# A change to a kernel

A Trainium2 kernel in raw Bass. Each change is traced through the code before it is run; then its result is given, and at the end why.

## The inputs

From the reference program:

~~~python
D_MODEL = 1024
BATCH = 1
SEQ = 512
DEPTH = 1
N_HEADS = 8
N_KV_HEADS = 2
HEAD_DIM = 64
GQA_GROUP = N_HEADS // N_KV_HEADS
ATTN_DIM = N_HEADS * HEAD_DIM
KV_DIM = N_KV_HEADS * HEAD_DIM
WINDOW = 128
ATTN_BLOCK = 128
ROT_DIM = HEAD_DIM // 4
ROPE_THETA = 500000.0
CONV_DIM = D_MODEL // 2
CONV_WIDTH = 3
SPLIT_SIZES = (ATTN_DIM, KV_DIM, KV_DIM, CONV_DIM, CONV_DIM, CONV_DIM, D_MODEL, D_MODEL)
PROJ_WIDTH = sum(SPLIT_SIZES)
SPLIT_POINTS = tuple(int(v) for v in np.cumsum(SPLIT_SIZES)[:-1])
N_GROUPS = 4
EXPERTS_PER_GROUP = 8
N_EXPERTS = N_GROUPS * EXPERTS_PER_GROUP
TOP_K = 2
D_FF_EXPERT = D_MODEL // 4
MOE_BLOCK = 128
NORM_EPS = 1e-6
MASK_VALUE = -1e30
DEPTH_2 = 2
ROPE_DIM = HEAD_DIM // 4
Q_BLOCK = 128
D_FF = 4 * D_MODEL
A_HEADS = 8
A_NOPE = HEAD_DIM - ROPE_DIM
A_KV_RANK = 256
IDX_HEADS = 8
IDX_DIM = 64
TOPK_MAX = 256
B_HEADS = 8
C_HEADS = 16
C_KV_GROUPS = 2
C_HPG = C_HEADS // C_KV_GROUPS
CMP_LEN = 32
CMP_STRIDE = 16
CMP_HIDDEN = 2 * HEAD_DIM
def setup_inputs(seed=0):
    out = dict(first_inputs(seed))
    for name, value in second_inputs(seed + 1).items():
        if name != "x":
            out[name + "_2"] = value
    return out
def setup_inputs(seed=0):
    import zlib
    import numpy as np
    out = dict(_drawn_inputs(seed))
    spreads = {}
    factors = {'q_norm_g': 6.533,
     'k_norm_g': 6.849,
     'attn_sink': 8.0,
     'b_router_group': 7.468,
     'b_router_expert': 4.617,
     'attn_norm_2': 3.842,
     'a_kv_norm_2': 8.0,
     'a_kidx_norm_2': 6.146,
     'c_b_gate_2': 18.426,
     'c_pe_k_2': 134.875,
     'c_pe_v_2': 188.552,
     'final_norm_2': 22.824,
     'mlp_norm_2': 4.717}
    for name, (base, spread) in spreads.items():
        noise = np.random.default_rng([zlib.crc32(name.encode()), seed]).standard_normal(out[name].shape)
        drawn = base * np.exp(spread * noise) if base else spread * noise
        out[name] = __import__('jax').numpy.asarray(drawn.astype(out[name].dtype))
    for name, factor in factors.items():
        out[name] = (out[name] * factor).astype(out[name].dtype)
    return out
~~~

## The kernel

This version passes the check below. Parts that the changes do not touch are left out, as marked.

~~~python
import concourse.bass as bass
from concourse import mybir
from concourse.alu_op_type import AluOpType as ALU
from contextlib import ExitStack
import numpy as np
F32 = mybir.dt.float32
F32R = mybir.dt.float32r
I32 = mybir.dt.int32
ACT = mybir.ActivationFunctionType
X = mybir.AxisListType.X
P = 128
T = 512
NT = T // P
# ... lines 14 to 16 left out
ROT = 8
EPS = 1e-6
NEG = -1e30
SCALE = HD ** -0.5
E = 32
G = 4
EG = E // G
# ... lines 24 to 30 stand in the diff
CMP_LEN, CMP_STRIDE = 32, 16
CMP_TURN, CMP_FIRST, CMP_SECOND = 2, 12, 36
KEEP = 128
RING = 3
BIG = 18900
SLOT = 4096
GELU_C = float((2 / np.pi) ** 0.5)
TAKEN = -3e38
# ... lines 39 to 45 stand in the diff
GAINS = {"norm1_g": 0, "norm2_g": 8, "attn0": 16, "mlp0": 24, "attn1": 32, "mlp1": 40}
NORMS = tuple(GAINS)
CONVW, CONVB = 48, 60
PAR = {}
# ... lines 50 to 55 left out
def constants():
    c = np.zeros((P, NCONST), np.float32)
    p, j = np.arange(P)[:, None], np.arange(P)[None, :]
    def put(name, a):
        c[:, CONST[name][0]:CONST[name][1]] = a
    put("ident", p == j)
    put("before", p < j)
    put("upto", np.concatenate([p <= j, np.ones((P, T - P), bool)], 1))
    band = np.zeros((P, 3 * P), np.float32)
    band[:, :P] = np.where(j >= p, 0, NEG)
    band[:, 2 * P:] = np.where(j <= p, 0, NEG)
    put("band", band)
    put("causal", np.concatenate([np.zeros((P, T - P)), np.where(j <= p, 0, NEG)], 1))
    t = (np.arange(NT)[None, :] * P + p)
    n = np.arange(32)
    ok = (n[None, None, :] * CMP_STRIDE + CMP_LEN - 1 <= t[:, :, None]) & (n < N_CMP)[None, None, :]
    put("cmp", np.where(ok, 0, NEG).reshape(P, -1))
    put("cmpok", t >= CMP_LEN - 1)
    inv = np.float32(500000.0) ** (-np.arange(0, 2 * ROT, 2, dtype=np.float32) / np.float32(2 * ROT))
# ... lines 75 to 81 stand in the diff
UP_JOBS, DOWN_JOBS = NF // EIGHTHS, 2 * NT
def mlp_steps():
    steps, job = [], 0
    order = [("up", 0)]
    for e in range(1, EIGHTHS):
        order += [("up", e), ("down", e - 1)]
    for kind, e in order + [("down", EIGHTHS - 1)]:
# ... lines 89 to 91 left out
MLP_STEPS = mlp_steps()
MLP_JOBS = EIGHTHS * (UP_JOBS + DOWN_JOBS)
JOBS, WIDTH = {}, {}
_at = 0
# ... lines 96 to 102 stand in the diff
               ("mlp0", MLP_JOBS - NT), ("tail4", NT + KD),
               ("nk", 2 * NT), ("nv", 2 * NT), ("nq", 4 * NT), ("turn_nk", 2), ("turn_nq", 8), ("cmp", 9),
               ("turn_o2", KD), ("no", 3 * NT), ("tail5", NT + KD), ("mlp1", MLP_JOBS)):
    JOBS[_n], WIDTH[_n] = _at, _w
# ... lines 107 to 126 left out
        for kind, e, first in MLP_STEPS:
# ... lines 128 to 141 left out
def moe_job(b, what):
    n = JOBS["moe"] + 5 * b
    last = b - (E - 2)
    if what == "turn":
        return n - 5 if b >= 2 else JOBS["moe"] + 2 * b
# ... lines 147 to 149 left out
def weight_plan(w):
# ... lines 151 to 155 left out
    def whole(name, src, last=None):
        plan.append((name, [(0, SLOT, SLOT // src.shape[1], 0, SLOT // src.shape[1], src)], last))
# ... lines 158 to 180 left out
        for kind, e, _ in MLP_STEPS:
# ... lines 182 to 189 left out
    for n, kind in enumerate("kv"):
# ... lines 191 to 196 left out
def build(nc, w, out):
    ctx = ExitStack()
    with ctx:
        address = {}
        free = [-(-nc.sbuf_base // 64) * 64]
        def sb(name, shape):
            address[name] = free[0]
            free[0] += -(-4 * int(np.prod(shape[1:])) // 32) * 32
            return nc.alloc_sbuf_tensor_at(name, shape, F32, offset=address[name])
        def over(name, shape, under, word):
            return nc.alloc_sbuf_tensor_at(name, shape, F32R, offset=address[under] + 4 * word)
        def sem(name):
# ... lines 209 to 215 stand in the diff
        ring = sb("ring", [P, RING, SLOT])
        big = sb("big", [P, BIG])
        scr = sb("scr", [P, 7, T])
        const = sb("const", [P, NCONST])
# ... lines 220 to 224 left out
        small = sb("small", [P, 512])
# ... lines 226 to 229 left out
        def cst(name):
            return const[:, CONST[name][0]:CONST[name][1]]
        def prm(name):
            return par[:, PAR[name][0]:PAR[name][1]]
        ident = cst("ident")
        upto = cst("upto")
        ones = upto[:, P:2 * P]
        earlier = cst("before")
        iota = cst("iota")
        cos4 = cst("cos").rearrange("p (t c) -> p t c", c=ROT)
        sin4 = cst("sin").rearrange("p (t c) -> p t c", c=ROT)
# ... lines 241 to 259 left out
        moe_parts = (("logit", 144), ("w1", 512), ("w2", 512), ("w3", 512), ("oh1", 128), ("oh2", 128), ("asg", 128),
                    ("rank", 128), ("cnt", 32), ("spill", 32), ("incl", 32), ("obase", 32), ("s", 256), ("xg", 2048),
                    ("xT", 2048), ("sg", 512), ("hid", 512), ("hidT", 512), ("y", 2048), ("picked", NT * D))
        a2 = carve(moe_parts)
# ... lines 264 to 278 left out
        proj_ready = sem("proj_ready")
        proj_evacuated = [sem(f"proj_evacuated{i}") for i in range(2)]
# ... lines 281 to 303 left out
        squared = sem("squared")
        hidden_hi = sem("hidden_hi")
        hidden_lo = sem("hidden_lo")
        logits_shifted = sem("logits_shifted")
# ... lines 308 to 318 stand in the diff
        silu_ready = sem("silu_ready")
        y_written = [sem(f"y_written{i}") for i in range(2)]
        spill_free = sem("spill_free")
        spill_arrived = sem("spill_arrived")
# ... lines 323 to 357 left out
        band, causal = cst("band"), cst("causal")
# ... lines 359 to 384 left out
        for h in range(8):
            for t in range(NT):
                r = 64 * (h % 2)
                n = (t + 1) * P
                items.append(dict(kind="fox", head=8 + h, t=t, n=n, blocks=list(range(t + 1)), mask=cmask(t),
                                  scores=[(bqT[r:r + 64, h // 2, t * P:(t + 1) * P], bkT[r:r + 64, h // 2, 0:n]),
                                          (ident[:, h:h + 1].broadcast_to([P, P]), ncum[:, 0:n])],
# ... lines 392 to 408 left out
        cmpmask = cst("cmp").rearrange("p (t n) -> p t n", t=NT)
        cmpok = cst("cmpok")
# ... lines 411 to 429 left out
                if n in ((11, 12, 13, 14), (1, 3, 5, 7))[c]:
                    cmp_item(1 - c, len(cmp_items) % NT)
        first_cmp = cmp_items[0]
        n_items = len(items)
# ... lines 434 to 444 stand in the diff
        qss = small[:, 192:232]
        negsink = small[:, 240:248]
# ... lines 447 to 452 stand in the diff
        ey = a2["y"].rearrange("p (b n) -> p b n", b=2)
        at_oh = sum(n for _, n in moe_parts[:[k for k, _ in moe_parts].index("oh1")])
        at = sum(n for _, n in moe_parts[:[k for k, _ in moe_parts].index("xg")])
        rows_of = [a2["picked"].rearrange("p (t n) -> p t n", t=NT),
# ... lines 457 to 460 left out
        asg = a2["asg"].rearrange("p (t n) -> p t n", t=NT)
        gexp, pexp = a2["w1"][:, 32:48], a2["s"][:, 24:28]
# ... lines 463 to 471 left out
        def heads(a, n):
            return a.unsqueeze(0).unsqueeze(0).broadcast_to([P, n, HD])
# ... lines 474 to 483 left out
        later_loads = [
# ... lines 485 to 487 left out
                 (prm("router_b")[:, G:G + E], everywhere(w["b_router_expert"][0])),
# ... lines 489 to 493 left out
                 (router_w3[:, :, G:G + E], w["w_router_expert"][0].rearrange("(k p) n -> p k n", p=P)),
# ... lines 495 to 512 left out
        def last_use(name, last):
            if isinstance(last, str):
                name, n = last.split("+")
                return proj_ready, JOBS[name] + int(n) + 1
# ... lines 517 to 519 left out
        def product(eng, n, i=0):
            eng.wait_ge(proj_ready, i * 10 + (n + 1))
        def copied(eng, n, i=0):
            eng.wait_ge(proj_evacuated[n % 2], i * 5 + (n // 2 + 1))
# ... lines 524 to 540 left out
        def shifted(n, dst, copy, eng):
            product(eng, n)
            copy(dst[0:HD, :], bank(n)[0:HD, :])
            copy(dst[HD:P, 0:T - 1], bank(n)[HD:P, 1:T]).then_inc(proj_evacuated[n % 2], 1)
# ... lines 545 to 552 left out
        def spilled(eng):
            eng.wait_ge(slots_ready, 2)
# ... lines 555 to 562 left out
        def _(sp):
# ... lines 564 to 566 left out
            def load_block(p, e):
                for o, a in ((0, w["w_gate_e"]), (F_E, w["w_up_e"])):
                    src = a[0][bass.ds(e, 1)].rearrange("e (k p) n -> p (e k) n", p=P)
                    sp.dma_start(gu[p][:, :, o:o + F_E], src).then_inc(gu_arrived[p], 16)
            def load_down(p, e):
                src = w["w_down_e"][0][bass.ds(e, 1)].rearrange("e (k p) n -> p (e k) n", p=P)
                sp.dma_start(dn[p], src).then_inc(dn_arrived[p], 16)
            def experts():
# ... lines 575 to 590 left out
                with sp.Fori(2, E // 2) as i:
# ... lines 592 to 598 left out
                down(1, E // 2 - 1, E - 1)
                with sp.If(spilled(sp) > 0):
                    for j in range(SPILL):
                        sp.wait_ge(spill_free, j + 1)
                        e = sp.value_load(spill_expert[0:1, j + 1:j + 2], min_val=0, max_val=E - 1)
                        for o, a in ((0, w["w_gate_e"]), (F_E, w["w_up_e"])):
                            src = a[0][bass.ds(e, 1)].rearrange("e (k p) n -> p (e k) n", p=P)
                            sp.dma_start(gu[0][:, :, o:o + F_E], src).then_inc(spill_arrived, 16)
                        src = w["w_down_e"][0][bass.ds(e, 1)].rearrange("e (k p) n -> p (e k) n", p=P)
                        sp.dma_start(dn[0], src).then_inc(spill_arrived, 16)
                    sp.wait_ge(spill_free, SPILL + 1)
                held[gu_slot[1]] = (gu_ready, E)
                held[gu_slot[0]] = (gu_ready, E - 1)
                held[dn_slot] = (proj_ready, moe_job(E - 1, "down") + 2)
# ... lines 613 to 623 left out
                held[s] = last_use(name, last)
            for t in range(NT):
                sp.wait_ge(final_ready, t + 1)
                sp.dma_start(out[0][t * P:(t + 1) * P, :], tok[:, t, :]).then_inc(stored, 16)
# ... lines 628 to 644 stand in the diff
                    product(pool, moe_job(b - 2, "turn") + 1)
                pool.indirect_dma_start(xg[:, b % 2, :], None, rows_dram[:, :],
                                        bass.IndirectOffsetOnAxis(ap=slot_token[:, b:b + 1], axis=0))\
                    .then_inc(gathered[b % 2], 16)
            def fetch(outputs):
                for p in range(2):
                    pool.wait_ge(y_written[p], 16 * (E // 2))
                for t in range(NT):
                    for k in range(2):
                        c = k * NT + t
                        pool.indirect_dma_start(rows_of[k][:, t, :], None, outputs,
                                                bass.IndirectOffsetOnAxis(ap=yrow[:, c:c + 1], axis=0))\
                            .then_inc(picked[t], 16)
            with pool.If(spilled(pool) > 0):
                for j in range(SPILL):
                    pool.wait_ge(spill_free, j + 1)
                    pool.indirect_dma_start(xg[:, 0, :], None, rows_dram[:, :],
                                            bass.IndirectOffsetOnAxis(ap=slot_token[:, E + j:E + j + 1], axis=0))\
# ... lines 663 to 665 left out
            with pool.Else():
                fetch(y_dram[0:E * P, :])
# ... lines 668 to 672 left out
            for m in range(2):
                pool.dma_start(wuk[:, m, :, 2 * ROT:HD], w["a_w_uk_2"][0][m * P:(m + 1) * P])\
# ... lines 675 to 705 left out
        def _(pe):
            def need(name):
                pe.wait_ge(w_arrived[slot_of[name]], arrived_at[name])
            def begin(n, i=0):
                if isinstance(i, int) and n // 2 + 5 * i <= 0:
                    return bank(n)
                pe.wait_ge(proj_evacuated[n % 2], i * 5 + n // 2)
                return bank(n)
            def turn(n, sources, i=0):
# ... lines 715 to 718 left out
                ins.then_inc(proj_ready, 1)
            def token_major(stage, name, width, first=0, before_norm=None):
                need(name)
                s = slot(name)
                for t in range(NT):
# ... lines 724 to 727 left out
                    ins.then_inc(proj_ready, 1)
                    if before_norm:
                        tail(before_norm, t)
            def feature_major(first, name, some=range(4)):
                need(name)
                s = slot(name)
                for m in some:
# ... lines 735 to 738 left out
                    ins.then_inc(proj_ready, 1)
# ... lines 740 to 803 left out
            def split_product(n, width, terms):
# ... lines 805 to 810 left out
                ins.then_inc(proj_ready, 1)
# ... lines 812 to 856 left out
            copied(pe, JOBS["vec"])
# ... lines 858 to 881 left out
            for m in range(KD):
                for c, (name, src) in enumerate((("ap", attnT), ("cp", conv))):
                    n = JOBS["merge"] + 2 * m + c
                    o = begin(n)
# ... lines 886 to 888 left out
                    ins.then_inc(proj_ready, 1)
# ... lines 890 to 893 left out
            n = JOBS["logits"]
            o = begin(n)
# ... lines 896 to 901 left out
            ins.then_inc(proj_ready, 1)
            n = JOBS["ranks"]
            o = begin(n)
            pe.wait_ge(assigned, 1)
            rank3 = o[:, 0:(NT + 1) * E].rearrange("p (t n) -> p t n", n=E)
            pe.matmul(o[:, 0:P], earlier, asg, start=True, stop=False)
            for s in range(NT - 1):
                pe.matmul(rank3[:, s + 1:NT, :], ones, asg[:, s:s + 1, :].broadcast_to([P, NT - 1 - s, E]), start=False,
                          stop=(s == NT - 2))
# ... lines 911 to 916 stand in the diff
                    turn(n + c, [xg[:, p, (4 * c + k) * P:(4 * c + k + 1) * P] for k in range(4)], i)
            def down(p, i, ahead):
                q = (p + ahead) % 2
                hidn, n = moe_product(p, i, "hidden", ahead), moe_product(p, i, "down", ahead)
                copied(pe, hidn, i)
                pe.wait_ge(dn_arrived[q], i * 16 + 16 * ((p + ahead) // 2 + 1))
                for half in range(2):
                    o = begin(n + half, i)
# ... lines 925 to 927 left out
                    ins.then_inc(proj_ready, 1)
# ... lines 929 to 931 left out
            def expert_block(p, i, last=False):
# ... lines 933 to 936 left out
                for m in range(2):
                    copied(pe, turns + m, i)
                if not before(p, i, 2):
                    pe.wait_ge(gu_taken, i * 2 + (p - 1))
                for k in range(KD):
                    if k == KD // 2 and not last:
                        turn_rows(1 - p, i, moe_product(p, i, "turn", 1), i + (1 + p))
                    ins = pe.matmul(psS[p][:, :], xT[:, p, k, :], gu[p][:, k, :], start=(k == 0), stop=(k == KD - 1))
# ... lines 945 to 952 left out
            def spill_block(j):
                pe.wait_ge(spill_gathered, j * 16)
                for c in range(2):
                    for k in range(4):
                        ins = pe.transpose(psT[c][:, k * P:(k + 1) * P], xg[:, 0, (4 * c + k) * P:(4 * c + k + 1) * P], ident)
# ... lines 958 to 960 left out
                for k in range(KD):
                    ins = pe.matmul(psS[0][:, :], xT[:, 0, k, :], gu[0][:, k, :], start=(k == 0), stop=(k == KD - 1))
                ins.then_inc(spill_gu, 1)
                pe.wait_ge(spill_hidden, j)
                for k in range(2):
                    ins = pe.transpose(psS[1][:, k * P:(k + 1) * P], ehid[:, 0, k * P:(k + 1) * P], ident)
# ... lines 967 to 975 left out
            with pe.If(spilled(pe) > 0):
                product(pe, moe_job(E - 1, "down") + 1)
# ... lines 978 to 993 left out
            for j in range(4):
# ... lines 995 to 998 left out
                ins.then_inc(proj_ready, 1)
            for t in range(NT):
# ... lines 1001 to 1003 left out
                ins.then_inc(proj_ready, 1)
# ... lines 1005 to 1010 left out
            ins.then_inc(proj_ready, 1)
            copied_all(pe, "turn_qi", 4)
            for t in range(1, NT):
                for h in range(8):
                    n, r = JOBS["index"] + 8 * (t - 1) + h, 64 * (h % 2)
                    pe.matmul(begin(n)[:, 0:(t + 1) * P], qiT[r:r + 64, h // 2, t * P:(t + 1) * P],
                              kiT[r:r + 64, 0:(t + 1) * P], start=True, stop=True).then_inc(proj_ready, 1)
# ... lines 1018 to 1034 left out
            def turn_twice(n, sources):
# ... lines 1036 to 1041 left out
                ins.then_inc(proj_ready, 1)
# ... lines 1043 to 1050 left out
            def compress(step):
# ... lines 1052 to 1057 left out
                elif step == CMP_FIRST:
                    copied_all(pe, "cmp", 5)
                    for s, kind in enumerate("kv"):
# ... lines 1061 to 1067 left out
                        ins.then_inc(proj_ready, 1)
                elif step == CMP_SECOND:
# ... lines 1070 to 1075 left out
                    ins.then_inc(proj_ready, 1)
# ... lines 1077 to 1081 left out
                    ins.then_inc(proj_ready, 1)
# ... lines 1083 to 1090 left out
        def _(act):
            chain = [0]
            def link(ins):
                chain[0] += 1
                ins.then_inc(act_chain, 1)
                act.wait_ge(act_chain, chain[0])
            def A(o, i, f, **kw):
                return nc.scalar.activation(o, i, f, **kw)
            def evac(n, o, width=512, f=ACT.Copy, **kw):
                product(act, n)
                A(o, bank(n)[:, 0:width], f, **kw).then_inc(proj_evacuated[n % 2], 1)
            def norm_tile(n, t):
# ... lines 1103 to 1113 left out
                A(rstd[:, c], ss[:, c], ACT.Sqrt).then_inc(root_ready, 1)
# ... lines 1115 to 1117 left out
            def norm_high(n, t):
                for half in range(2):
                    m = norm_turn(n, t, half)
                    copied(act, m)
# ... lines 1122 to 1167 left out
            def out_projection(n, name):
# ... lines 1169 to 1171 left out
                    product(act, m)
                    A(hT_hi[:, k, :], bank(m)[:, :], ACT.Copy).then_inc(out_hi, 1)
                    if k < 2:
                        split_weight(first + k)
# ... lines 1176 to 1182 stand in the diff
                for kind, e, first in MLP_STEPS:
                    for half in range(2):
                        if kind == "up":
                            for f in range(2 * half, 2 * half + 2):
# ... lines 1187 to 1190 left out
                                A(S[f % 2], bank(n)[:, :], ACT.Relu).then_inc(proj_evacuated[n % 2], 1)
                                copied(act, n)
# ... lines 1193 to 1202 left out
            copied(act, JOBS["vec"])
            norm(0)
            for t in range(NT):
# ... lines 1206 to 1208 left out
                A(v1[:, t, :], bank(n)[:, P:2 * P], ACT.Copy).then_inc(proj_evacuated[n % 2], 1)
# ... lines 1210 to 1212 left out
            A(qss[:, 0:40], qss[:, 0:40], ACT.Sqrt).then_inc(head_root, 1)
# ... lines 1214 to 1228 left out
            def hidden_out(p, i, ahead):
                n = moe_product(p, i, "hidden", ahead)
                product(act, n, i)
                A(ehidT[:, (p + ahead) % 2, :], bank(n)[:, 0:F_E], ACT.Copy).then_inc(proj_evacuated[n % 2], 1)
            def outputs(p, i, ahead):
# ... lines 1234 to 1237 left out
                for half in range(2):
                    product(act, n + half, i)
                    A(ey[:, q, half * 512:(half + 1) * 512], bank(n + half)[:, :], ACT.Copy)\
                        .then_inc(proj_evacuated[(n + half) % 2], 1)
            def store(p, i, ahead):
                q, n = (p + ahead) % 2, moe_product(p, i, "down", ahead)
                for half in range(2):
                    copied(act, n + half, i)
                row = i * (2 * P) + (p + ahead) * P
                act.dma_start(y_dram[bass.ds(row, P), :], ey[:, q, :]).then_inc(y_written[q], 16)
# ... lines 1248 to 1263 left out
            def spill_block(j):
# ... lines 1265 to 1272 left out
                act.dma_start(y_dram[bass.ds(j * P + (E - 1) * P, P), :], ey[:, 0, :]).then_inc(spill_written, 16)
                act.wait_ge(spill_written, j * 16)
            moe_pairs(act, expert_block)
            with act.If(spilled(act) > 0):
                act.wait_ge(y_written[0], 16 * (E // 2))
# ... lines 1278 to 1280 left out
            for t in range(NT):
# ... lines 1282 to 1289 left out
                A(wb[:, t, :], o[:, 336:352], ACT.Copy).then_inc(proj_evacuated[n % 2], 1)
            act.wait_ge(head_mean, 2)
            A(qss[:, 0:8], qss[:, 0:8], ACT.Sqrt).then_inc(head_root, 1)
# ... lines 1293 to 1308 left out
            A(ncum[0:8, :], bank(n)[0:8, :], ACT.Copy).then_inc(proj_evacuated[n % 2], 1)
# ... lines 1310 to 1329 left out
            for half in range(2):
                for t in range(NT):
# ... lines 1332 to 1334 left out
                    else:
                        product(act, n)
                        A(kv2[:, t, 664:768], bank(n)[:, 0:104], ACT.Copy)
                        A(gate2[:, t, :], bank(n)[:, 104:152], ACT.Copy).then_inc(proj_evacuated[n % 2], 1)
# ... lines 1339 to 1347 left out
            def compress(step):
# ... lines 1349 to 1351 left out
                elif step == CMP_TURN + 2:
# ... lines 1353 to 1358 left out
                    ins.then_inc(proj_evacuated[n % 2], 1)
# ... lines 1360 to 1362 left out
                elif step == CMP_SECOND + 2:
# ... lines 1364 to 1366 left out
                    A(kcBD[HD:P, 32:64], bank(n)[HD:P, 0:32], ACT.Copy).then_inc(proj_evacuated[n % 2], 1)
# ... lines 1368 to 1371 left out
        def _(dve):
            chain = [0]
            def link(ins):
                chain[0] += 1
                ins.then_inc(dve_chain, 1)
                dve.wait_ge(dve_chain, chain[0])
            def tt(o, a, b, op):
                return nc.vector.tensor_tensor(o, a, b, op)
            def ts(o, a, s1, s2=None, op0=ALU.mult, op1=None):
                if op1 is None:
                    return nc.vector.tensor_scalar(o, a, s1, None, op0)
                return nc.vector.tensor_scalar(o, a, s1, s2, op0, op1)
            def evac_to(n):
                product(dve, n)
                return bank(n)
            def norm_scale(n, t):
                c, nth = slice(NT * n + t, NT * n + t + 1), NT * n + t + 1
                dve.wait_ge(sumsq_ready, nth)
                ts(ss[:, c], ss[:, c], 1.0 / D, EPS, ALU.mult, ALU.add).then_inc(mean_ready, 1)
                dve.wait_ge(root_ready, nth)
                nc.vector.reciprocal(rstd[:, c], rstd[:, c]).then_inc(rstd_ready, 1)
            def norm_whole(n, t):
                g = GAINS[NORMS[n]]
                for half in range(2):
# ... lines 1396 to 1400 left out
                    tt(dst, evac_to(m).rearrange("p (k n) -> p k n", k=4), gain, ALU.mult).then_inc(proj_evacuated[m % 2], 1)
# ... lines 1402 to 1425 left out
            def add_to_x(stage, i, t, c0, c1):
                n = job(stage, i)
                xs = x[:, t, c0:c1]
                tt(xs, evac_to(n)[:, 0:c1 - c0], xs, ALU.add).then_inc(proj_evacuated[n % 2], 1)
            def rope(view, heads, temps, signal=None):
                x1, x2 = view[:, :, :, 0:ROT], view[:, :, :, ROT:2 * ROT]
                shape = [P, NT, heads, ROT]
# ... lines 1433 to 1445 left out
            def attention(first, count, meanwhile=None):
                for i in range(first, first + count + 3):
                    if i < first + count:
# ... lines 1449 to 1452 left out
                        if it["kind"] == "cmp":
# ... lines 1454 to 1458 left out
                            tt(s3, s3, st.unsqueeze(2).broadcast_to([P, 8, 32]), ALU.subtract).then_inc(masked, 1)
# ... lines 1460 to 1500 left out
            def finish(k):
# ... lines 1502 to 1528 left out
                else:
                    ts(dst, o[:, 0:HD], f).then_inc(out_taken[k % 2], 1)
            def out_projection(n, name):
                for k in range(KD):
                    m = JOBS[f"turn_o{n}"] + k
                    dve.wait_ge(out_hi, (n - 1) * KD + k + 1)
                    tt(hT_lo[:, k, :], evac_to(m)[:, :], hT_hi[:, k, :].bitcast(F32), ALU.subtract).then_inc(out_lo, 1)
                    dve.wait_ge(out_lo, (n - 1) * KD + k + 1)
                    nc.vector.nop().then_inc(proj_evacuated[m % 2], 1)
# ... lines 1538 to 1561 left out
            for t in range(NT):
                n = JOBS["q"] + t
                o = evac_to(n)
                nc.vector.tensor_copy(qk[:, t, 0:512].rearrange("p (j g d) -> p j g d", j=4, g=2),
                                      o[:, :].rearrange("p (g j d) -> p j g d", j=4, g=2))\
                    .then_inc(proj_evacuated[n % 2], 1)
# ... lines 1568 to 1576 left out
            ts(qss[:, 0:40], qss[:, 0:40], 1.0 / HD, EPS, ALU.mult, ALU.add).then_inc(head_mean, 1)
            for m in range(4):
                n = JOBS["cx"] + m
                o = evac_to(n)
                copied(dve, JOBS["cc"] + m)
                tt(u[:, m, 1:T + 1], o[:, :], u[:, m, 1:T + 1], ALU.mult).then_inc(proj_evacuated[n % 2], 1)
            copied_all(dve, "cx", 4)
            for m in range(4):
                cw = [vec[:, CONVW + 4 * j + m:CONVW + 4 * j + m + 1] for j in range(3)]
                cb = vec[:, CONVB + m:CONVB + m + 1]
                link(ts(conv[:, m, :], u[:, m, 0:T], cw[0], cb, ALU.mult, ALU.add))
# ... lines 1588 to 1591 left out
                o = evac_to(n)
                tt(conv[:, m, :], o[:, :], conv[:, m, :], ALU.mult).then_inc(proj_evacuated[n % 2], 1)
            dve.wait_ge(head_root, 1)
            link(nc.vector.reciprocal(qss[:, 0:40], qss[:, 0:40]))
            link(ts(qss3[:, :, 0:8], qss3[:, :, 0:8], SCALE))
            link(tt(qk4, qk4, qss[:, 0:40].unsqueeze(2).broadcast_to([P, 40, HD]), ALU.mult))
            dve.wait_ge(params_loaded, PARAM_LOADS * 16)
            link(ts(negsink, prm("sink"), -1.0))
            link(tt(qk, qk, prm("qk_gain").unsqueeze(1).broadcast_to([P, NT, 640]), ALU.mult))
# ... lines 1601 to 1603 left out
            for m in range(KD):
                for c, gate in enumerate((ga, gc)):
                    n = JOBS["merge"] + 2 * m + c
                    o = evac_to(n)
                    tt(gate[:, m, :], o[:, :], gate[:, m, :], ALU.mult).then_inc(proj_evacuated[n % 2], 1)
                for c in range(2):
                    copied(dve, JOBS["merge"] + 2 * m + c)
# ... lines 1611 to 1614 left out
            logit = a2["logit"].rearrange("p (t n) -> p t n", t=NT)
            n = JOBS["logits"]
            o = evac_to(n)
            tt(logit, o[:, 0:NT * 36].rearrange("p (t n) -> p t n", t=NT),
               prm("router_b").unsqueeze(1).broadcast_to([P, NT, 36]), ALU.add).then_inc(proj_evacuated[n % 2], 1)
            copied(dve, n)
            gl, el = logit[:, :, 0:G], logit[:, :, G:36]
            def bc(a, shape):
                return a.unsqueeze(2).broadcast_to(shape)
            def first_max(values, width, best, work, hot):
                shape = [P, NT, width]
                link(nc.vector.tensor_reduce(best, values, X, ALU.max))
                link(tt(work, values, bc(best, shape), ALU.is_equal))
                link(tt(work, work, iota[:, 0:width].unsqueeze(1).broadcast_to(shape), ALU.mult))
                link(nc.vector.tensor_reduce(where, work, X, ALU.min))
                link(tt(hot, iota[:, 0:width].unsqueeze(1).broadcast_to(shape), bc(where, shape), ALU.is_equal))
            def s4(k):
                return a2["s"][:, 4 * k:4 * k + 4]
            where, gbest, best1, best2, den, pick = (s4(k) for k in range(6))
            g16 = a2["w1"][:, 0:16].rearrange("p (t n) -> p t n", t=NT)
            hot_g = a2["w1"][:, 16:32].rearrange("p (t n) -> p t n", t=NT)
            work = a2["w2"][:, 0:128].rearrange("p (t n) -> p t n", t=NT)
            inside = a2["w3"][:, 0:128].rearrange("p (t n) -> p t n", t=NT)
            oh = [a2[k].rearrange("p (t n) -> p t n", t=NT) for k in ("oh1", "oh2")]
            first_max(gl, G, gbest, g16, hot_g)
            link(tt(gexp.rearrange("p (t n) -> p t n", t=NT), gl, bc(gbest, [P, NT, G]), ALU.subtract))
            link(ts(g16, hot_g, -1.0, -NEG, ALU.add, ALU.mult))
            link(tt(inside.rearrange("p t (g e) -> p t g e", g=G), el.rearrange("p t (g e) -> p t g e", g=G),
                    g16.unsqueeze(3).broadcast_to([P, NT, G, EG]), ALU.add))
            first_max(inside, E, best1, work, oh[0])
# ... lines 1645 to 1651 stand in the diff
            link(nc.vector.tensor_reduce(den, gexp.rearrange("p (t n) -> p t n", t=NT), X, ALU.add))
            link(ts(pick, pexp, 1.0, None, ALU.add))
            link(tt(den, den, pick, ALU.mult))
            link(nc.vector.reciprocal(g12[:, 0, :], den))
            link(tt(g12[:, 1, :], g12[:, 0, :], pexp, ALU.mult))
            n = JOBS["ranks"]
            o = evac_to(n)
            rank = a2["rank"].rearrange("p (t n) -> p t n", t=NT)
            cnt, spill, incl, obase = a2["cnt"], a2["spill"], a2["incl"], a2["obase"]
            nc.vector.tensor_copy(a2["rank"], o[:, 0:P])
            nc.vector.tensor_copy(cnt, o[:, P:P + E]).then_inc(proj_evacuated[n % 2], 1)
            copied(dve, n)
            def over(dst, src, tmp, strict):
                op = ALU.is_gt if strict else ALU.is_ge
                link(ts(dst, src, float(P), None, op))
                for k in (2, 3):
                    link(ts(tmp, src, float(k * P), None, op))
                    link(tt(dst, dst, tmp, ALU.add))
            w2_32 = a2["w2"][:, 128:160]
            over(spill, cnt, w2_32, True)
            link(nc.vector.memset(a2["w2"][:, 160:192], 1.0))
            link(nc.vector.tensor_tensor_scan(incl, a2["w2"][:, 160:192], spill, 0.0, ALU.mult, ALU.add))
            link(tt(obase, incl, spill, ALU.subtract))
            link(ts(obase, obase, float(E - 1), None, ALU.add))
            rk, ek, ob, q, tmp, blk, row = (a2["s"][:, 32 + 8 * j:40 + 8 * j] for j in range(7))
            shape = [P, 2, NT, E]
            both = big[:, at_oh:at_oh + 2 * NT * E].rearrange("p (k t n) -> p k t n", k=2, t=NT)
# ... lines 1679 to 1685 stand in the diff
            link(nc.vector.tensor_reduce(ek, work8, X, ALU.add))
            link(tt(work4, both, each(obase), ALU.mult))
            link(nc.vector.tensor_reduce(ob, work8, X, ALU.add))
            link(ts(ek, ek, 64.0, None, ALU.add))
            over(q, rk, tmp, False)
            link(tt(blk, ob, q, ALU.add))
            link(tt(blk, blk, ek, ALU.subtract))
            link(ts(tmp, q, 0.0, None, ALU.is_gt))
# ... lines 1694 to 1704 stand in the diff
            link(tt(reach, incl.unsqueeze(1).broadcast_to([P, SPILL, E]),
                    number.unsqueeze(2).broadcast_to([P, SPILL, E]), ALU.is_le))
            link(nc.vector.tensor_reduce(which, reach, X, ALU.add))
            link(ts(which, which, float(E - 1), None, ALU.min))
            nc.vector.tensor_copy(spill_expert[:, 1:1 + SPILL], which)
            nc.vector.tensor_copy(spill_expert[:, 0:1], incl[:, E - 1:E]).then_inc(slots_ready, 1)
            gain2 = vec[:, GAINS["norm2_g"]:GAINS["norm2_g"] + KD]
            def turned_rows(p, n, i):
                for half in range(2):
                    o = bank(n + half)
                    product(dve, n + half, i)
                    tt(xT[:, p, 4 * half:4 * half + 4, :], o[:, :].rearrange("p (k n) -> p k n", k=4),
                       gain2[:, 4 * half:4 * half + 4].unsqueeze(2).broadcast_to([P, 4, P]), ALU.mult)\
                        .then_inc(proj_evacuated[(n + half) % 2], 1)
# ... lines 1719 to 1729 left out
            def spill_block(j):
                dve.wait_ge(spill_turned, j)
                for half in range(2):
                    ins = tt(xT[:, 0, 4 * half:4 * half + 4, :], psT[half][:, :].rearrange("p (k n) -> p k n", k=4),
                             gain2[:, 4 * half:4 * half + 4].unsqueeze(2).broadcast_to([P, 4, P]), ALU.mult)
# ... lines 1735 to 1751 left out
            for t in range(NT):
                n = JOBS["ai"] + t
                nc.vector.tensor_copy(tok[:, t, 512:1024], evac_to(n)[:, :]).then_inc(proj_evacuated[n % 2], 1)
# ... lines 1755 to 1759 left out
            link(ts(qss[:, 0:4], qss[:, 0:4], 1.0 / 256, EPS, ALU.mult, ALU.add))
# ... lines 1761 to 1764 left out
            ts(qss[:, 4:8], qss[:, 4:8], 1.0 / HD, EPS, ALU.mult, ALU.add).then_inc(head_mean, 1)
            tt(sp_part(0).rearrange("p (t n) -> p t n", t=NT), wb[:, :, 8:16],
               prm("forget_b").unsqueeze(1).broadcast_to([P, NT, 8]), ALU.add).then_inc(forget_z, 1)
            link(ts(wb[:, :, 0:8], wb[:, :, 0:8], 8 ** -0.5 * 64 ** -0.5))
# ... lines 1769 to 1778 left out
            for t in range(NT):
                n = JOBS["aq"] + t
                ts(tok[:, t, 0:512], evac_to(n)[:, :], SCALE).then_inc(proj_evacuated[n % 2], 1)
# ... lines 1782 to 1788 left out
            for j in range(4):
                n = JOBS["kh"] + j
                tt(khT[:, j, :], evac_to(n)[:, :], krT, ALU.add).then_inc(proj_evacuated[n % 2], 1)
# ... lines 1792 to 1816 left out
            tt(gate2, gate2, prm("gate_b").unsqueeze(1).broadcast_to([P, NT, 48]), ALU.add).then_inc(gate_ready, 1)
# ... lines 1818 to 1822 left out
            for c in range(4):
                for t in range(NT):
                    n = JOBS["nq"] + NT * c + t
                    ts(tok[:, t, :].rearrange("p (j g d) -> p j g d", g=2, d=HD)[:, 4 * (c % 2):4 * (c % 2) + 4, c // 2, :],
                       evac_to(n)[:, 0:256].rearrange("p (j d) -> p j d", d=HD), SCALE).then_inc(proj_evacuated[n % 2], 1)
# ... lines 1828 to 1831 left out
            def compress(step):
# ... lines 1833 to 1835 left out
                elif step == CMP_FIRST + 3:
                    dve.wait_ge(cmp_zeroed, 4)
                    for s in range(2):
# ... lines 1839 to 1841 left out
                        nc.vector.tensor_copy(chid[:, s, :].rearrange("p (g n) -> p g n", g=2)[:, :, 0:N_CMP],
                                              o[:, 0:2 * N_CMP].rearrange("p (g n) -> p g n", g=2))\
                            .then_inc(proj_evacuated[n % 2], 1)
# ... lines 1845 to 1849 left out
                elif step == CMP_FIRST + 7:
# ... lines 1851 to 1853 left out
                    ts(cpart(1), cpart(1), -40 / GELU_C, None, ALU.max).then_inc(gelu_in, 1)
# ... lines 1855 to 1859 left out
                elif step == CMP_SECOND + 2:
# ... lines 1861 to 1865 left out
                    last.then_inc(proj_evacuated[n % 2], 1)
# ... lines 1867 to 1892 left out
~~~

## The check

Each version is built for the chip and then run in the instruction-level simulator with its race detector on. The run must end, and the outputs must be finite and agree with the reference within bounds. A version can fail by a data race, a semaphore race, a deadlock, NaN or inf, wrong values, a read of memory that it has not written, or a refusal by the build. The simulator fills memory that was never written with NaN and refuses most reads of bytes that still belong to an earlier tile.

## Change 1, to the kernel above

~~~diff
--- before.py
+++ after.py
@@ -24,7 +24,6 @@
 F_E = 256
 SPILL = 7
 NB = E + SPILL
-TABW = 40
 F = 4096
 NF = F // P
 N_CMP = 31
@@ -39,7 +38,7 @@
 CONST = {}
 _at = 0
 for _n, _w in (("ident", P), ("before", P), ("upto", T), ("band", 3 * P), ("causal", T), ("cmp", NT * 32),
-               ("cmpok", NT), ("cos", NT * ROT), ("sin", NT * ROT), ("iota", E), ("token", NT)):
+               ("cmpok", NT), ("cos", NT * ROT), ("sin", NT * ROT), ("iota", P), ("token", NT)):
     CONST[_n] = (_at, _at + _w)
     _at += _w
 NCONST = _at
@@ -75,7 +74,7 @@
     ang = t.astype(np.float32)[:, :, None] * inv.astype(np.float32)[None, None, :]
     put("cos", np.cos(ang).reshape(P, -1))
     put("sin", np.sin(ang).reshape(P, -1))
-    put("iota", np.arange(E)[None, :] - 64.0 + 0 * p)
+    put("iota", j - 64.0 + 0 * p)
     put("token", t)
     return c
 EIGHTHS = 8
@@ -96,7 +95,7 @@
 for _n, _w in (("vec", 1),
                ("norm0", KD), ("q", NT), ("kv", NT), ("cc", 4), ("cx", 4), ("cb", 4), ("ga", KD),
                ("turn_q", 5), ("gc", KD), ("turn_o0", 4), ("merge", 2 * KD), ("wo", NT), ("tail1", NT + KD),
-               ("logits", 1), ("ranks", 1), ("moe", 5 * E),
+               ("logits", 1), ("ranks", 1), ("table", 1), ("moe", 5 * E),
                ("norm2", KD), ("ai", NT), ("ax", NT), ("aq", NT), ("bv", NT), ("turn_small", 4), ("kh", 4), ("vh", NT),
                ("turn_qi", 4), ("forget", 1), ("index", 8 * (NT - 1)), ("bq", 4), ("turn_aq", 4), ("bk", 4),
                ("turn_o1", KD), ("ao", 3 * NT), ("tail3", NT + KD),
@@ -209,7 +208,6 @@
             return ctx.enter_context(nc.semaphore(name))
         rows_dram = nc.dram_tensor("rows_dram", [T, D], F32, kind="Internal").ap()
         y_dram = nc.dram_tensor("y_dram", [NB * P, D], F32, kind="Internal").ap()
-        tab_dram = nc.dram_tensor("tab_dram", [P * TABW, 1], I32, kind="Internal").ap()
         x = sb("x", [P, NT, D])
         hT = sb("hT", [P, KD, T])
         tok = sb("tok", [P, NT, D])
@@ -308,11 +306,7 @@
         logits_exp = sem("logits_exp")
         assigned = sem("assigned")
         slots_ready = sem("slots_ready")
-        table_zeroed = sem("table_zeroed")
-        zeros_made = sem("zeros_made")
         rows_stored = sem("rows_stored")
-        scattered = sem("scattered")
-        table_loaded = sem("table_loaded")
         gathered = [sem(f"gathered{i}") for i in range(2)]
         gu_ready = sem("gu_ready")
         gu_taken = sem("gu_taken")
@@ -434,11 +428,8 @@
         kiT, krT = a3["kiT"], a3["krT"]
         S, PR, PT = ([scr[:, i, :] for i in at] for at in ((0, 1), (2, 3, 4), (5, 6)))
         yrow = small[:, 0:8].bitcast(I32)
-        trow = small[:, 8:16].bitcast(I32)
         spill_expert = small[:, 16:24].bitcast(I32)
-        token_id = small[:, 24:28].bitcast(I32)
-        slot_token = small[:, 32:32 + TABW].bitcast(I32)
-        zeros_i = small[:, 80:80 + TABW].bitcast(I32)
+        slot_token = small[:, 32:32 + NB].bitcast(I32)
         g12 = small[:, 120:128].rearrange("p (k t) -> p k t", k=2)
         ss = small[:, 128:160]
         rstd = small[:, 160:192]
@@ -447,6 +438,8 @@
         esink = small[:, 256:288]
         xg = a2["xg"].rearrange("p (b n) -> p b n", b=2)
         xT = a2["xT"].rearrange("p (b k n) -> p b k n", b=2, k=KD)
+        hot_row = a2["xg"][:, 0:2 * NT * P].rearrange("p (c n) -> p c n", c=2 * NT)
+        hot_block = a2["xT"][:, 0:2 * NT * NB].rearrange("p (c n) -> p c n", c=2 * NT)
         sg = a2["sg"].rearrange("p (b n) -> p b n", b=2)
         ehid = a2["hid"].rearrange("p (b n) -> p b n", b=2)
         ehidT = a2["hidT"].rearrange("p (b n) -> p b n", b=2)
@@ -628,17 +621,7 @@
             sp.wait_ge(stored, NT * 16)
         @block.gpsimd
         def _(pool):
-            nc.gpsimd.memset(zeros_i.bitcast(F32), 0.0).then_inc(zeros_made, 1)
-            pool.wait_ge(zeros_made, 1)
-            pool.dma_start(tab_dram.rearrange("(p n) o -> p (n o)", p=P), zeros_i).then_inc(table_zeroed, 16)
-            pool.wait_ge(table_zeroed, 16)
-            pool.wait_ge(slots_ready, 1)
-            for c in range(2 * NT):
-                pool.indirect_dma_start(tab_dram[:, :], bass.IndirectOffsetOnAxis(ap=trow[:, c:c + 1], axis=0),
-                                        token_id[:, c % NT:c % NT + 1], None).then_inc(scattered, 16)
-            pool.wait_ge(scattered, 2 * NT * 16)
-            pool.dma_start(slot_token, tab_dram.rearrange("(p n) o -> p (n o)", p=P)).then_inc(table_loaded, 16)
-            pool.wait_ge(table_loaded, 16)
+            copied(pool, JOBS["table"])
             pool.wait_ge(rows_stored, 16)
             for b in range(E):
                 if b >= 2:
@@ -911,6 +894,12 @@
             for s in range(NT):
                 ins = pe.matmul(rank3[:, NT, :], ones, asg[:, s, :], start=(s == 0), stop=(s == NT - 1))
             ins.then_inc(proj_ready, 1)
+            n = JOBS["table"]
+            o = begin(n)
+            pe.wait_ge(slots_ready, 1)
+            for c in range(2 * NT):
+                ins = pe.matmul(o[:, 0:NB], hot_row[:, c, :], hot_block[:, c, :], start=(c == 0), stop=(c == 2 * NT - 1))
+            ins.then_inc(proj_ready, 1)
             def turn_rows(p, i, n, count):
                 pe.wait_ge(gathered[p], count * 16)
                 for c in range(2):
@@ -1176,7 +1165,7 @@
                 for c in range(3):
                     then_split(first + c)
                     if c == 0:
-                        A(small[:, 310:311], small[:, 80:81], ACT.Sqrt)
+                        A(small[:, 310:311], ident[:, 0:1], ACT.Sqrt)
                 norm(TAIL[name])
                 then_split(first + 3)
             def mlp(l):
@@ -1645,7 +1634,6 @@
             link(ts(work, oh[0], NEG))
             link(tt(inside, inside, work, ALU.add))
             first_max(inside, E, best2, work, oh[1])
-            nc.vector.tensor_copy(token_id, cst("token"))
             tt(asg, oh[0], oh[1], ALU.add).then_inc(assigned, 1)
             tt(pexp, best2, best1, ALU.subtract).then_inc(logits_shifted, 1)
             dve.wait_ge(logits_exp, 2)
@@ -1679,7 +1667,7 @@
             work4 = a2["w3"][:, 0:256].rearrange("p (k t n) -> p k t n", k=2, t=NT)
             work8 = a2["w3"][:, 0:256].rearrange("p (c n) -> p c n", n=E)
             def each(a):
-                return a.unsqueeze(1).unsqueeze(1).broadcast_to(shape)
+                return a[:, 0:E].unsqueeze(1).unsqueeze(1).broadcast_to(shape)
             link(tt(work4, both, rank.unsqueeze(1).broadcast_to(shape), ALU.mult))
             link(nc.vector.tensor_reduce(rk, work8, X, ALU.add))
             link(tt(work4, both, each(iota), ALU.mult))
@@ -1694,11 +1682,18 @@
             link(tt(blk, blk, tmp, ALU.mult))
             link(tt(blk, blk, ek, ALU.add))
             link(nc.vector.scalar_tensor_tensor(out=row, in0=q, scalar=-float(P), in1=rk, op0=ALU.mult, op1=ALU.add))
-            link(nc.vector.scalar_tensor_tensor(out=tmp, in0=row, scalar=float(TABW), in1=blk, op0=ALU.mult, op1=ALU.add))
-            nc.vector.tensor_copy(trow, tmp).then_inc(slots_ready, 1)
-            dve.wait_ge(slots_ready, 1)
+            link(ts(tmp, row, -64.0, None, ALU.add))
+            tt(hot_row, iota.unsqueeze(1).broadcast_to([P, 2 * NT, P]), bc(tmp, [P, 2 * NT, P]), ALU.is_equal)
+            link(ts(ob, blk, -64.0, None, ALU.add))
+            link(tt(hot_block, iota[:, 0:NB].unsqueeze(1).broadcast_to([P, 2 * NT, NB]), bc(ob, [P, 2 * NT, NB]), ALU.is_equal))
+            token = cst("token").unsqueeze(1).unsqueeze(3).broadcast_to([P, 2, NT, NB])
+            hot_block4 = hot_block.rearrange("p (k t) n -> p k t n", k=2)
+            tt(hot_block4, hot_block4, token, ALU.mult).then_inc(slots_ready, 1)
             link(nc.vector.scalar_tensor_tensor(out=tmp, in0=blk, scalar=float(P), in1=row, op0=ALU.mult, op1=ALU.add))
             nc.vector.tensor_copy(yrow, tmp)
+            n = JOBS["table"]
+            o = evac_to(n)
+            nc.vector.tensor_copy(slot_token, o[:, 0:NB]).then_inc(proj_evacuated[n % 2], 1)
             which, number = a2["s"][:, 88:88 + SPILL], a2["s"][:, 96:96 + SPILL]
             reach = a2["w1"][:, 64:64 + SPILL * E].rearrange("p (j n) -> p j n", j=SPILL)
             link(ts(number, iota[:, 0:SPILL], 64.0, None, ALU.add))
~~~

### Trace

1. Hunks in the order of the diff.
 - `TABW` goes. `iota` widens from `E`=32 to `P`=128 columns, with values `j - 64.0`.
 - A job `("table", 1)` goes in between `ranks` and `moe`.
 - `tab_dram` and four semaphores go: `table_zeroed`, `zeros_made`, `scattered`, `table_loaded`.
 - `trow`, `token_id` and `zeros_i` go. `slot_token` becomes `small[:, 32:71]`.
 - `hot_row` covers 1024 words of `xg`; `hot_block` covers 312 words of `xT`.
 - Pool loses its zero, scatter and load steps, and now waits `copied(pool, JOBS["table"])`.
 - PE gains eight accumulating matmuls.
 - ACT's dummy `Sqrt` reads `ident[:, 0:1]`.
 - DVE loses the token copy, slices `each`, builds the one-hots and evacuates the table.

2. Constant. `put("iota", j - 64.0 + 0 * p)` broadcasts [1,128] with [128,1] to [128,128], which matches the new width. `token` follows with 4 columns. NCONST goes from 1896 to 1992 words, 384 bytes more. Several allocations are left out, so the total cannot be formed, and the growth is small. Each printed user still gets a width that fits: `first_max` slices `0:width`, `number` slices `0:SPILL`, and `each` now slices `0:E`. `each(obase)` slices 32 of 32. No mismatch in the printed lines.

3. Job numbers. With KD=8 and NT=4: vec 0, norm0 1-8, q 9-12, kv 13-16, cc 17-20, cx 21-24, cb 25-28, ga 29-36, turn_q 37-41, gc 42-49, turn_o0 50-53, merge 54-69, wo 70-73, tail1 74-85, logits 86, ranks 87, table 88, and moe starts at 89 where it used to start at 88. Does a flipped parity harm later stages? `begin` waits `proj_evacuated[n % 2]` at `i * 5 + n // 2`, `copied` waits `n // 2 + 1`, and every printed evacuation increments by `n % 2`. A loop trip takes ten jobs, five of each parity whatever the base. For job 89, the wait on semaphore 1 is 44, which the odd jobs 1..87 supply exactly (44 of them). For job 90, semaphore 0 must reach 45, which jobs 0..88 supply only if table increments it. It does: `nc.vector.tensor_copy(slot_token, o[:, 0:NB]).then_inc(proj_evacuated[n % 2], 1)`. The bodies of `moe_product` and `bank` are left out. The printed callers always pair the bank and the semaphore through the same n.

4. `proj_ready`. `product` for table wants 89. The PE block adds one increment after the last of its eight matmuls, so ranks gives 88 and table 89. The first moe turn then gives 90, which is what `product(89)` asks. The counts stay aligned.

5. Can the new waits form a cycle? PE at table waits for semaphore 0 ≥ 44 (logits evacuated) and `slots_ready` ≥ 1. DVE reaches that increment after the ranks evacuation, which waits for PE's previous job. DVE then waits for table's product, which PE can now issue. Pool waits for 45, then `rows_stored`, then gathers. PE's `turn_rows` waits for the gathers. The chain runs one way.

6. Is Pool's wait ambiguous? Semaphore 0 reaches 45 by jobs 0,2,...,88. Job 90 is a moe turn fed by `gathered`, which follows Pool's wait. No later increment can stand in for it.

7. DVE arithmetic. `row = rk - 128*q` lies in 0..127. `tmp = row - 64` matches `iota` at column row. `blk` is an expert 0..31 or a spill block from 32 to 38, since `obase` starts at 31 and q is at least 1. `ob = blk - 64` matches within 39 columns. For a token with row 5 and blk 3, `hot_row[p,c,5]`=1 and `hot_block[p,c,3]`=1 times its token number. The matmul computes `lhsT.T @ rhs`, so output [5,3] gets the token, as the old table held at partition row, column blk. Each slot is hit by one (p,c) pair, and empty slots get 0, as the zeroed table gave. Column c is k*4+t, and the token view `[P,2,NT,NB]` repeats `token[:, t]` over k, matching the old `c % NT`.

8. Precision. The operands are F32 with values up to 511 against 1.0, and the sum has one nonzero term. The Trainium skill page on PSUM describes fp32 accumulation. Every other term is a product with a finite zero. The copy to I32 receives an integer. No loss shows.

9. DVE hazards. The `tmp` write is linked before `hot_row` reads it. `hot_row` itself is not linked: can PE see it incomplete? After it come two linked instructions and then the multiply that increments `slots_ready`. The skill's PSUM page calls VectorE's queue strict FIFO, and the linked waits stand between, so `hot_row` precedes the increment. `hot_block` is linked before its in-place multiply. `ob` is overwritten after `blk` has consumed it through links. `tmp` is overwritten two links after `hot_row` read it. The removed `dve.wait_ge(slots_ready, 1)` guarded nothing that is read next, as `blk` and `row` were linked. `yrow` is followed by the final `slots_ready` increment to 2, behind which `spilled` waits.

10. Shapes and legality. `bc(tmp, [P, 8, P])` turns [P,8] into [P,8,1] and broadcasts. The 4-D views have partition plus three free dims, like the existing `shape`. `hot_row` (8*128=1024) and `hot_block` (312) fit in 2048 words each. The matmul has K=128, M=128, N=39: 156 bytes in bank 88%2=0. `start` is true at c=0 only, so `has_written` is cleared once and the others add. Ranks used the other parity. DVE reads one PSUM operand.

11. The early write into `xg`/`xT`. Big offsets: `s` ends at 2576, so `hot_row` is 2576..3600 and `hot_block` 4624..4936 relative to the carve. Does an earlier phase's reader remain? DVE is past the logits and ranks products, hence past PE's reads for merge, wo and logits. The first-phase layout and the source of the `rows_dram` store are left out, so a DMA still reading these words cannot be excluded from the printed lines; nothing printed puts it there. On the other side, Pool's gather into `xg` follows the table evacuation, which follows PE's last read. DVE's `xT` writes follow `product(table)` in its own queue.

12. ACT's dummy read. `ident` is a loaded constant that PE uses in transposes long before, and ACT is ordered after those through `proj_ready`. sqrt(0) and sqrt(1) are finite. The old source `small[:, 80:81]` lost its writer, and this printed read of it was moved.

13. `slot_token` columns: gathers use b ≤ 31 and E+j ≤ 38, all within the 39 columns written on 128 partitions.

14. Weighing. No fault follows from the printed lines. The riskiest new access is DVE's write of `hot_row` over `xg` with PE reading it and Pool overwriting it. PE's side is closed by `pe.wait_ge(slots_ready, 1)`, Pool's by `copied(pool, JOBS["table"])`. What remains is an unseen phase-one reader of those words, or a left-out line that depends on job parity. The forecast is a pass.

Verdict before the run: it passes the check (chance of passing: 85 in 100).

### Result

The version passed the check.

## Why change 1 passed

A near version read memory that it had not written, or went out of bounds:

~~~text
RuntimeError: Attempt to read data for sbuf tensor small_61 (id: 18) accessed memory that's uninitialized
~~~

From that version to this one:

~~~diff
--- before.py
+++ after.py
@@ -1166,5 +1166,5 @@
                     then_split(first + c)
                     if c == 0:
-                        A(small[:, 310:311], small[:, 80:81], ACT.Sqrt)
+                        A(small[:, 310:311], ident[:, 0:1], ACT.Sqrt)
                 norm(TAIL[name])
                 then_split(first + 3)
~~~

The easiest place to break was a reader far from the table code. `zeros_i = small[:, 80:80 + TABW]` covered columns 80 to 119, and Pool's `nc.gpsimd.memset(zeros_i.bitcast(F32), 0.0)` is the only printed writer of column 80. The change removes both. ACT's `out_projection` issues a dummy square root between the weight splits, and before the change it read `small[:, 80:81]` as its input.

In the kernel before the change the memset protected that read. It precedes the scatter, the table load and every gather on Pool, and the printed `out_projection` code serves the later `turn_o` stages.

The near version keeps `small[:, 80:81]` and stops with "sbuf tensor small_61 ... accessed memory that's uninitialized". The only line that differs is the `A(small[:, 310:311], ...)` one, so its input is the operand at fault. This version reads `ident[:, 0:1]`, a constant that PE already uses in transposes, holding 0 or 1, whose roots are finite.

The rule comes from the check and the message: most reads of bytes never written are refused, and this activation's read of `small[:, 80:81]` was. On a chip the stale word would reach only `small[:, 310:311]`. No printed line reads that column, so harm there is not shown (not run).

The trace in hindsight. Step 12 decided it: "The old source `small[:, 80:81]` lost its writer", and the read now goes to `ident`. Step 14 ranked `hot_row` as the riskiest access instead, while the near version broke at step 12's place. The recount agrees: constants 1896 to 1992 words, table job 88, first moe job 89, Pool's wait 45, `NB` 39, `hot_row` at 2576 to 3600. Step 11 rested on the left-out first layout and `rows_dram` store, step 3 on the left-out `moe_product` and `bank`, and step 2 on an incomplete space total. The pass settles these doubts for the build and the simulator only.

To carry over. When a change deletes a buffer and the memset that filled it, search the whole kernel for raw column slices of the same tensor, such as a dummy activation's input, and name who still writes those bytes.
